# A change to a kernel

A Trainium2 kernel in raw Bass. Each change is traced through the code before it is run; then its result is given, and at the end why.

## The inputs

From the reference program:

~~~python
D_MODEL = 1024
BATCH = 1
SEQ = 1024
DEPTH = 1
DEC_BATCH = 8
DEC_SEQ = 16
PAST_LEN = 256
CHUNK = 64
Q_BLOCK = 128
SB_HEADS = 8
SB_HEAD_DIM = 64
SB_WIDTH = SB_HEADS * SB_HEAD_DIM
HG_HEADS = 4
HG_HEAD_DIM = 128
HG_WIDTH = HG_HEADS * HG_HEAD_DIM
MIX_WIDTH = SB_WIDTH + HG_WIDTH
IN_COLS = 3 * SB_WIDTH + 4 * HG_WIDTH
SPLITS = [SB_WIDTH, 2 * SB_WIDTH, 3 * SB_WIDTH, 3 * SB_WIDTH + HG_WIDTH,
          3 * SB_WIDTH + 2 * HG_WIDTH, 3 * SB_WIDTH + 3 * HG_WIDTH]
N_MEM = 256
MEM_HEADS = 4
MEM_HEAD_DIM = 128
MEM_WIDTH = MEM_HEADS * MEM_HEAD_DIM
D_FF = 4 * D_MODEL
EPS = 1e-6
kernel_name = 'hybrid_sb_hgrn2_stream_encoder'
_drawn_inputs = setup_inputs
def setup_inputs(seed: int = 0) -> dict:
    key = jax.random.key(seed)
    ks = jax.random.split(key, 24)
    def nrm(k, shape, scale):
        return jax.random.normal(k, shape, jnp.float32) * scale
    def gain(k, shape):
        return 1.0 + 0.02 * jax.random.normal(k, shape, jnp.float32)
    return {
        'x_prompt': nrm(ks[0], (BATCH, SEQ, D_MODEL), 1.0),
        'x_sample': nrm(ks[1], (DEC_BATCH, DEC_SEQ, D_MODEL), 1.0),
        'mem_prompt': nrm(ks[2], (BATCH, N_MEM, D_MODEL), 1.0),
        'cache_sb_k': nrm(ks[3], (DEPTH, DEC_BATCH, PAST_LEN, SB_HEADS, SB_HEAD_DIM), 1.0),
        'cache_sb_v': nrm(ks[4], (DEPTH, DEC_BATCH, PAST_LEN, SB_HEADS, SB_HEAD_DIM), 1.0),
        'state_hgrn': nrm(ks[5], (DEPTH, DEC_BATCH, HG_HEADS, HG_HEAD_DIM, HG_HEAD_DIM), 0.3),
        'cache_mem_k': nrm(ks[6], (DEPTH, DEC_BATCH, N_MEM, MEM_HEADS, MEM_HEAD_DIM), 1.0),
        'cache_mem_v': nrm(ks[7], (DEPTH, DEC_BATCH, N_MEM, MEM_HEADS, MEM_HEAD_DIM), 1.0),
        'lb_logits': nrm(ks[8], (DEPTH, HG_WIDTH), 0.5),
        'norm_mix': gain(ks[9], (DEPTH, D_MODEL)),
        'w_in': nrm(ks[10], (DEPTH, D_MODEL, IN_COLS), D_MODEL ** -0.5),
        'sb_gain': gain(ks[11], (DEPTH, SB_WIDTH)),
        'hg_gain': gain(ks[12], (DEPTH, HG_HEADS, HG_HEAD_DIM)),
        'w_out': nrm(ks[13], (DEPTH, MIX_WIDTH, D_MODEL), MIX_WIDTH ** -0.5),
        'norm_mem_q': gain(ks[14], (DEPTH, D_MODEL)),
        'norm_mem_kv': gain(ks[15], (DEPTH, D_MODEL)),
        'w_mq': nrm(ks[16], (DEPTH, D_MODEL, MEM_WIDTH), D_MODEL ** -0.5),
        'w_mk': nrm(ks[17], (DEPTH, D_MODEL, MEM_WIDTH), D_MODEL ** -0.5),
        'w_mv': nrm(ks[18], (DEPTH, D_MODEL, MEM_WIDTH), D_MODEL ** -0.5),
        'w_mo': nrm(ks[19], (DEPTH, MEM_WIDTH, D_MODEL), MEM_WIDTH ** -0.5),
        'norm_ffn': gain(ks[20], (DEPTH, D_MODEL)),
        'w_ffn1': nrm(ks[21], (DEPTH, D_MODEL, D_FF), D_MODEL ** -0.5),
        'w_ffn2': nrm(ks[22], (DEPTH, D_FF, D_MODEL), D_FF ** -0.5),
        'norm_final': gain(ks[23], (D_MODEL,)),
    }
def setup_inputs(seed=0):
    import zlib
    import numpy as np
    out = dict(_drawn_inputs(seed))
    spreads = {}
    factors = {'sb_gain': 4.648,
     'hg_gain': 8.0,
     'norm_mem_q': 8.0,
     'norm_mem_kv': 2.87,
     'norm_ffn': 3.711,
     'norm_final': 2.904}
    for name, (base, spread) in spreads.items():
        noise = np.random.default_rng([zlib.crc32(name.encode()), seed]).standard_normal(out[name].shape)
        drawn = base * np.exp(spread * noise) if base else spread * noise
        out[name] = __import__('jax').numpy.asarray(drawn.astype(out[name].dtype))
    for name, factor in factors.items():
        out[name] = (out[name] * factor).astype(out[name].dtype)
    return out
~~~

## The kernel

This version passes the check below. Parts that the changes do not touch are left out, as marked.

~~~python
from contextlib import ExitStack
import concourse.bass as bass
from concourse import mybir
F32 = mybir.dt.float32
F32R = mybir.dt.float32r
U8 = mybir.dt.uint8
ALU = mybir.AluOpType
ACT = mybir.ActivationFunctionType
AX_X = mybir.AxisListType.X
P = 128
D = 1024
KB = D // P
SEQ = 1024
NS, NQ = 8, 16
PAST = 256
NT = SEQ // P + 1
SMP = NT - 1
T = NT * P
TG = T // 3
SBW, HGW, MEMW = 512, 512, 512
HD = 64
PAIRS = SBW // P
HG_HEADS = HGW // P
NMEM = 256
MEM_HEADS = MEMW // P
# ... lines 26 to 59 left out
class Order:
    def __init__(self, eng, sem):
        self.eng, self.sem, self.n, self.it, self.per = eng, sem, 0, 0, 0
    def then(self, ins):
        ins.then_inc(self.sem, 1)
        self.n += 1
        self.eng.wait_ge(self.sem, self.it * self.per + self.n)
# ... lines 67 to 72 left out
def build(nc, a, o, stop=99):
    ctx = ExitStack()
    with ctx:
        def sb(name, shape, dt=F32, where=ctx):
            return where.enter_context(nc.sbuf_tensor("sbuf_" + name, shape, dt))
        def sem(name):
            return ctx.enter_context(nc.semaphore(name))
        PS = ctx.enter_context(nc.psum_tensor("PS", [P, 8, 512], F32))
        cst = sb("cst", [P, C_END])
        lvl = sb("lvl", [P, len(LEVELS) + 1, P], U8)
        ident = cst[:, C_ID:C_ID + P]
        with ExitStack() as alias:
            h_hi = sb("h_hi", [P, KB, T], F32R, where=alias)
            h_lo = sb("h_lo", [P, KB, T], F32R, where=alias)
# ... lines 87 to 96 left out
        with ExitStack() as heads:
            g_N3 = sb("g_N3", [P, T], where=heads)
            g_N = [sb(f"g_N{i}", [P, T], where=heads) for i in range(3)] + [g_N3]
            with ExitStack() as ph:
# ... lines 101 to 105 left out
                s_o = sb("s_o", [P, T], where=ph)
                s_E = [sb(f"s_E{i}", [P, 1024], where=ph) for i in range(3)]
                s_aT = sb("s_aT", [P, 2, 512], where=ph)
                s_cK = sb("s_cK", [P, 8, P], where=ph)
                s_cV = sb("s_cV", [P, 16, P], where=ph)
# ... lines 111 to 116 stand in the diff
                g_qT = sb("g_qT", [P, T], where=ph)
                g_kT = sb("g_kT", [P, T], where=ph)
# ... lines 119 to 133 left out
        with ExitStack() as ph0:
# ... lines 135 to 137 left out
            st = sb("st", [P, 3, NT], where=ph0)
            with ExitStack() as ph:
# ... lines 140 to 147 stand in the diff
                u_hi = sb("u_hi", [P, FB, T], F32R, where=ph)
                u_lo = sb("u_lo", [P, FB, T], F32R, where=ph)
                f_r = sb("f_r", [P, T], where=ph)
                f_s = xn[:].rearrange("p a b -> p (a b)")[:, 0:T]
        landed = [sem(f"landed{i}") for i in range(RAWS)]
        cut_hi = [sem(f"cut_hi{i}") for i in range(RAWS)]
        cut_lo = [sem(f"cut_lo{i}") for i in range(RAWS)]
        slot_free = [sem(f"slot_free{i}") for i in range(SLOTS)]
# ... lines 156 to 166 left out
        def cut_hi_unit(act, use, s):
# ... lines 168 to 170 left out
            act.activation(w_hi[s][:], raw[s % 2][:], ACT.Copy).then_inc(cut_hi[s % 2], 1)
        def cut_lo_unit(dve, use, s):
# ... lines 173 to 176 left out
            dve.tensor_tensor(w_lo[s][:], raw[s % 2][:], w_hi[s][:].bitcast(F32),
                              ALU.subtract).then_inc(cut_lo[s % 2], 1)
# ... lines 179 to 182 left out
        bar = sem("bar")
# ... lines 184 to 191 left out
        def ld(name):
            if name not in io:
                io[name] = sem("ld_" + name)
# ... lines 195 to 413 left out
        def norm_turn(pe, n, t):
            pe.wait_ge(N["xn"], n.base + t + 1)
            for half_ in range(2):
                if t >= 2 and norm_banks(n, t) < 4:
                    pe.wait_ge(N["lo"], 2 * (n.base + t - 2) + half_ + 1)
# ... lines 419 to 425 left out
                last.then_inc(N["tr"], 1)
# ... lines 427 to 429 left out
        def project(pe, s, bank, ntok=T, group=TG):
            for g in range(ntok // group):
                tok = slice(g * group, (g + 1) * group)
                out = PS[:, bank + g, 0:group]
                for kb in range(KB):
                    hi, lo = w_hi[s][:, kb * P:(kb + 1) * P], w_lo[s][:, kb * P:(kb + 1) * P]
# ... lines 436 to 439 left out
        grp = sem("grp")
        gev = sem("gev")
        def project_group(pe, s, use, g, index, bank, rotate, part=0, parts=1):
# ... lines 443 to 446 left out
            elif not isinstance(index, int) or 3 * index + g >= rotate:
                pe.wait_ge(gev, 3 * index + g - rotate + 1)
            tok = slice(g * TG, (g + 1) * TG)
            out = PS[:, bank, 0:TG]
            for kb in range(part * KB // parts, (part + 1) * KB // parts):
                hi, lo = w_hi[s][:, kb * P:(kb + 1) * P], w_lo[s][:, kb * P:(kb + 1) * P]
# ... lines 453 to 455 left out
            if part == parts - 1:
                last.then_inc(slot_free[s] if g == 2 else grp, 1)
        def copy_group(act, s, use, g, index, bank, dst, scale):
            if g == 2:
                projected(act, use, s)
            else:
                act.wait_ge(grp, 2 * index + g + 1)
            act.activation(dst[:, g * TG:(g + 1) * TG], PS[:, bank, 0:TG], ACT.Copy, scale=scale).then_inc(gev, 1)
# ... lines 464 to 469 left out
        dv_order, dv_chain = sem("dv_order"), []
# ... lines 471 to 474 left out
        sb_z = sem("sb_z")
        sb_abs, sb_ex, sb_ln = sem("sb_abs"), sem("sb_ex"), sem("sb_ln")
        sb_arg = sem("sb_arg")
        sb_a = sem("sb_a")
# ... lines 479 to 484 stand in the diff
        sb_kst = sem("sb_kst")
        sb_vst = [sem(f"sb_vst{i}") for i in range(2)]
        sb_ost = sem("sb_ost")
        steps = []
        for i in (4, 0, 5, 1, 6, None, 2, 7, 3):
            steps += [(i, first, min(4, i + 1 - first)) for first in reversed(range(0, i + 1, 4))] \
                if i is not None else [None]
        US = steps.index(None)
        UP = len(steps)
        UT = UP * PAIRS
        EVACS = 10
        EXTRA = {1: "E", 2: "K", 3: "c0", 5: "c1"}
        chunk_of = {}
        for u in range(UT):
            p, v = divmod(u, UP)
            for what in (["V"] if v == 0 else []) + ([EXTRA[v]] if v in EXTRA else []) + ["a"]:
                chunk_of[what, u if what == "a" else p] = len(chunk_of)
        def step_of(u):
            return steps[u % UP]
        def keys_of(u):
            return step_of(u)[2] * P if step_of(u) else PAST + NQ
        def diagonal(u):
            return step_of(u) is None or step_of(u)[1] + step_of(u)[2] == step_of(u)[0] + 1
        def last_of_out(u):
            return step_of(u) is None or step_of(u)[1] == 0
        def outs_before(u):
            return EVACS * (u // UP) + sum(1 if steps[v] else 2 for v in range(u % UP) if last_of_out(v))
        def z_of(u):
            return PS[:, 2 * (u % 2):2 * (u % 2) + 2, 0:keys_of(u)]
        def flat_of(u):
# ... lines 515 to 521 stand in the diff
                return [(HG_ORDER[n // 6], n // 2 % 3, n % 2, 2) for n in range(max(0, 2 * v - 1), min(24, 2 * v + 1))]
            before = sum(HALVES[:v])
            return [(n // 6, n // 2 % 3, n % 2, 2) for n in range(before, before + HALVES[v])]
        def next_index(p, s):
            return 3 * p + 3 + s if p + 1 < PAIRS else hg_index(0, s)
        def next_use(p, s):
            return unit_sb(p + 1, s) if p + 1 < PAIRS else unit(0, s)
        def cuts(u):
            p, v = divmod(u, UP)
            if p == PAIRS - 1:
# ... lines 532 to 544 left out
        def sb_pe(pe):
            def z(u):
# ... lines 547 to 552 left out
                if step_of(u):
                    i, first, n = step_of(u)
                    for hh in range(2):
                        rows = slice(HD * hh, HD * hh + HD)
# ... lines 557 to 566 left out
            def turned(what, at):
                pe.wait_ge(sb_te, chunk_of[what, at])
            def transposes(u):
# ... lines 570 to 575 left out
                if not step_of(u):
                    pe.wait_ge(sb_own, u // UP + 1)
# ... lines 578 to 585 left out
            def extra(u):
                p, v = divmod(u, UP)
                if v == 1:
                    turned("E", p)
                    pe.transpose(PS[:, 4, 0:P], s_k[p % 2][:, SEQ:T], ident)
                    pe.transpose(PS[:, 5, 0:P], s_v[:, SEQ:T], ident).then_inc(sb_tc, 1)
# ... lines 592 to 596 left out
                    eight(lambda t: s_cK[:, t, :], f"c{g}", p)
            def av(u):
                p, v = divmod(u, UP)
                pe.wait_ge(sb_te, chunk_of["a", u] + 1)
                vt = s_vt[p % 2]
                if diagonal(u):
                    pe.wait_ge(sb_o, outs_before(u))
                if step_of(u):
                    i, first, n = step_of(u)
                    for j in range(n):
                        for hh in range(2):
                            last = pe.matmul(PS[HD * hh:HD * hh + HD, 6, 0:P],
                                             vt[:, first + j, HD * hh:HD * hh + HD],
                                             s_aT[:, hh, j * P:(j + 1) * P],
                                             start=diagonal(u) and j == 0, stop=first == 0 and j == n - 1)
# ... lines 612 to 627 stand in the diff
                p, v = divmod(u, UP)
                late = u + 2 < UT and late_scores(u)
# ... lines 630 to 632 left out
                if ahead:
                    s, g, part, parts = fills(u)[0]
                    project_group(pe, s, next_use(p, s), g, next_index(p, s), 7, 1, part, parts)
                if u:
                    av(u - 1)
                if ahead:
                    z(u + 2)
                if v == 0:
                    pe.wait_ge(gev, 9 * p + 9)
                    eight(lambda t: s_v[:, t * P:(t + 1) * P], "V", p)
                extra(u)
                for n, (s, g, part, parts) in enumerate(fills(u)):
# ... lines 645 to 647 left out
                        project_group(pe, s, next_use(p, s), g, next_index(p, s), 7, 1, part, parts)
                    if late and not ahead and n == 0:
# ... lines 650 to 655 stand in the diff
                e, f = weights_of(u), flat_of(u)
                act.wait_ge(sb_z, u + 1)
# ... lines 658 to 670 left out
            def copy_out(u):
                n = step_of(u)[2] if step_of(u) else 3
# ... lines 673 to 678 stand in the diff
                    act.wait_ge(sb_vst[p % 2], 32 * (p // 2))
                act.activation(s_vt[p % 2][:, 0:SMP, :].rearrange("p (b t) c -> p b (t c)", b=2), PS[:, 4:6, :],
                               ACT.Copy).then_inc(sb_te, 1)
            def copy_extra(u):
                p, v = divmod(u, UP)
# ... lines 684 to 688 left out
                if v == 1:
                    act.activation(s_kt[:, SMP, :], PS[:, 4, 0:P], ACT.Copy)
                    act.activation(s_vt[p % 2][:, SMP, :], PS[:, 5, 0:P], ACT.Copy).then_inc(sb_te, 1)
                elif v == 2:
                    act.activation(s_kt[:, 0:SMP, :].rearrange("p (b t) c -> p b (t c)", b=2), PS[:, 4:6, :],
                                   ACT.Copy).then_inc(sb_te, 1)
                else:
                    g = (v - 3) // 2
                    act.activation(s_KT[:, 4 * g:4 * g + 4, 0:PAST],
                                   PS[:, 4:6, :].rearrange("p b c -> p (b c)").rearrange("p (s k) -> p s k", k=PAST),
                                   ACT.Copy).then_inc(sb_te, 1)
# ... lines 700 to 707 left out
            for u in range(UT):
                weights(u)
                if u % UP == 0:
                    copy_values(u // UP)
# ... lines 712 to 714 left out
                    copy_next(u)
                inside = not step_of(u) and u // UP < PAIRS - 1
# ... lines 717 to 722 stand in the diff
                if late:
                    explog(u + 2)
                for use, s in cuts(u):
# ... lines 726 to 728 left out
        def sb_dve(dve):
            od = in_order(dve)
            def exponent(u):
                n, e, z = keys_of(u), weights_of(u), z_of(u)
                w = P if step_of(u) else NQ
                tri, neg = (C_TRI, C_NEG) if step_of(u) else (C_TRI16, C_NEG16)
# ... lines 735 to 753 left out
            def prepare(p):
                dve.wait_ge(gev, 9 * p + 6)
                if p:
                    dve.wait_ge(sb_z, UP * (p - 1) + US + 1)
                for hh in range(2):
                    rows = slice(hh * HD, (hh + 1) * HD)
                    dve.tensor_copy(s_QB[rows, :, hh * NQ:(hh + 1) * NQ],
                                    s_q[p % 2][rows, SEQ:T].rearrange("p (s c) -> p s c", c=NQ))
                dve.tensor_copy(s_KT[:, :, PAST:PAST + NQ],
                                s_k[p % 2][:, SEQ:T].rearrange("p (s c) -> p s c", c=NQ)).then_inc(sb_prep, 1)
            def own(u):
                p = u // UP
                dve.wait_ge(sb_a, u + 1)
                if p:
                    dve.wait_ge(sb_tc, chunk_of["a", u - UP] + 1)
                for g in range(2):
                    ins = dve.tensor_tensor(s_own[:, g, :].rearrange("p (s c) -> p s c", c=NQ),
                                            weights_of(u)[:, g, PAST:PAST + NQ].unsqueeze(1).broadcast_to([P, NS, NQ]),
                                            cst[:, C_BLK + g * P:C_BLK + (g + 1) * P]
                                            .rearrange("p (s c) -> p s c", c=NQ), ALU.mult)
                ins.then_inc(sb_own, 1)
            def out(u):
                p = u // UP
                dve.wait_ge(sb_av, u + 1)
                if step_of(u):
                    i = step_of(u)[0]
                    if p:
# ... lines 781 to 786 stand in the diff
                    rows = slice(hh * HD, (hh + 1) * HD)
                    dve.tensor_copy(s_o[rows, SEQ:T].rearrange("p (s c) -> p s c", c=NQ),
                                    PS[rows, 6, 0:2 * P].rearrange("p (s c) -> p s c", c=32)
                                    [:, :, hh * NQ:(hh + 1) * NQ]).then_inc(sb_o, 1)
            for u in range(UT):
                exponent(u)
                if u >= 2 and last_of_out(u - 2):
                    out(u - 2)
                if u % UP == 2:
                    prepare(u // UP)
                if not step_of(u):
                    own(u)
                for use, s in cuts(u - 1) if u else ():
                    cut_lo_unit(dve, use, s)
            for u in (UT - 2, UT - 1):
                if last_of_out(u):
                    out(u)
        names = ("tcap tln karg k cum tr i gcap gln gsp gsig gate darg dexp ql lvl pred "
                 "ecum qe kdarg kdexp kd kdt im u s o sout oh sq ms lr rs eg x s0 el st_x st_s st_z").split()
        G = {n: sem("hg_" + n) for n in names}
# ... lines 807 to 835 left out
        M = {n: sem("mem_" + n) for n in
# ... lines 837 to 848 left out
        def hg_pe(pe):
            def values_first(h, cs):
                pe.wait_ge(gev, hg_copied(h, 2))
                for c in cs:
                    t0, t1 = thirds[c]
                    if h:
                        pe.wait_ge(G["s"], SMP * h)
# ... lines 856 to 862 left out
                    last.then_inc(G["tr"], 1)
            def mem_norm():
                pe.wait_ge(G["lr"], LASTH)
                for t in range(2):
                    pe.wait_ge(M["xn"], t + 1)
                    for half_ in range(2):
# ... lines 869 to 872 left out
                        last.then_inc(M["tr"], 1)
            def mem_kv(j):
# ... lines 875 to 880 left out
                for kb in range(KB):
                    hi, lo = w_hi[s][:, kb * P:(kb + 1) * P], w_lo[s][:, kb * P:(kb + 1) * P]
# ... lines 883 to 1029 left out
        def hg_act(act):
# ... lines 1031 to 1045 left out
            def values(h, cs):
                if h:
                    act.wait_ge(G["o"], 2 * h)
                for c in cs:
                    t0, t1 = thirds[c]
# ... lines 1051 to 1399 left out
        def add_out(tag):
            return sem(f"{tag}_y"), sem(f"{tag}_add")
# ... lines 1402 to 1438 left out
        def out_dve(dve, sems, round0, nkb, norm, banks=(4, 5, 6, 7), scaled=lambda dve, p, t: None,
# ... lines 1440 to 1443 left out
            for p in range(passes):
# ... lines 1445 to 1466 left out
                        norm_step(dve, norm, t)
                for s in pass_slots(p):
# ... lines 1469 to 1478 stand in the diff
                pe.wait_ge(G["oh"], 2 * HG_HEADS)
            if p == 0 and t == 1:
# ... lines 1481 to 1485 left out
        def wo_first(act, p):
            if p == 0:
# ... lines 1488 to 1490 left out
                for k in (4, 5, 6):
                    act.activation(h_hi[:, k, :], flat_row(r_lo, k), ACT.Copy).then_inc(M["hr"], 1)
                act.wait_ge(G["x"], HG_HEADS)
                act.activation(h_hi[:, 7, :], g_out[:], ACT.Copy).then_inc(M["hr"], 1)
        def wo_after(dve, p, t):
            if p == 0 and t == 4:
                hg_scaled(dve, LASTH)
            if p == 0 and t in (5, 6, 7):
                dve.wait_ge(M["hr"], t)
                dve.tensor_tensor(h_lo[:, t - 1, :], flat_row(r_lo, t - 1), h_hi[:, t - 1, :].bitcast(F32),
                                  ALU.subtract).then_inc(M["lr"], 1)
            if p == 1 and t == 0:
                dve.wait_ge(M["hr"], 8)
                dve.tensor_tensor(h_lo[:, 7, :], g_out[:], h_hi[:, 7, :].bitcast(F32), ALU.subtract).then_inc(M["lr"], 1)
# ... lines 1505 to 1507 left out
                dve.wait_ge(M["pow"], 1)
                return m_st[:, 1, t:t + 1]
# ... lines 1510 to 1516 stand in the diff
        c_V = [tiles_of(r_lo[:, 6:8, :]), tiles_of(r_hi[:, 6:8, :])]
        c_KT = tiles_of(r_hi[:, 4:6, :])
        units_c = [(hd, t, min(2, SMP - t) or 1) for hd in range(MEM_HEADS) for t in range(0, NT, 2)]
        UH = len(units_c) // MEM_HEADS
        NU = len(units_c)
        CZ = (0, 1, 6)
        def zbank(n, nt):
            return PS[:, CZ[n % 3], 0:nt * NMEM]
        def c_P(n):
            return c_w[:, n % 3, :] if n % 3 < 2 else cst[:, C_TRI:C_TRI + 2 * NMEM]
        def c_PT(n):
            return gain[:, (n % 2) * 2 * NMEM:(n % 2 + 1) * 2 * NMEM]
# ... lines 1529 to 1532 left out
        def stat(i, n):
            hd, t, nt = units_c[n]
            return c_st[:, i, hd * NT + t:hd * NT + t + nt]
        def ogroup(n):
            hd, t, nt = units_c[n]
# ... lines 1538 to 1541 left out
        def mq_pe(pe):
            for n, (j, g) in enumerate(MQ):
                if g == 0:
                    wait_unit(pe, unit(R_MQ, j), j)
                pe.wait_ge(N["lo"], 2 * (n_mq.base + 3 * g + 3))
# ... lines 1547 to 1551 left out
                for kb in range(KB):
                    hi, lo = w_hi[j][:, kb * P:(kb + 1) * P], w_lo[j][:, kb * P:(kb + 1) * P]
# ... lines 1554 to 1556 left out
                last.then_inc(slot_free[j] if g == 2 else grp, 1)
                if n < 2:
                    norm_turn(pe, n_mq, NT - 2 + n)
        def mq_copy(act, n):
# ... lines 1561 to 1563 left out
            else:
                act.wait_ge(grp, MQ_GRP + n + 1)
            act.activation(c_q[:, j, g * TG:(g + 1) * TG], mq_bank(n), ACT.Copy).then_inc(c_ev, 1)
        def mq_between(act, t):
            if t == NT - 2:
                mq_copy(act, 0)
        def mq_act(act):
# ... lines 1571 to 1592 stand in the diff
            def z(n):
                hd, t, nt = units_c[n]
                if n >= 3:
                    pe.wait_ge(CN["ex"], n - 2)
                if t < SMP:
                    for j in range(nt):
                        last = pe.matmul(zbank(n, nt)[:, j * NMEM:(j + 1) * NMEM],
                                         c_q[:, hd, (t + j) * P:(t + j + 1) * P], c_kT[:, hd, :],
                                         start=True, stop=True)
                    last.then_inc(CN["z"], 1)
# ... lines 1603 to 1613 stand in the diff
                pe.wait_ge(ld_K[hd % 2], 16 * (hd // 2) + 16)
                if k:
                    pe.wait_ge(CN["ke"], k)
                for j in range(4):
                    last = pe.transpose(PS[:, 7, j * P:(j + 1) * P], c_K[hd % 2][:, 4 * (k % 4) + j, :], ident)
                last.then_inc(CN["kt"], 1)
            def transposes(n):
# ... lines 1621 to 1654 stand in the diff
            keys(0)
            z(1)
            keys(1)
# ... lines 1658 to 1665 stand in the diff
                    av(n - 1)
                transposes(n)
            av(NU - 1)
        def cross_act(act):
            def ex(n):
                act.wait_ge(CN["nb"], 2 * n + 2)
                if n >= 3:
                    act.wait_ge(CN["tr"], n - 2)
                nt = units_c[n][2]
                for j in range(nt):
                    cols = slice(j * NMEM, (j + 1) * NMEM)
                    ins = act.activation(c_P(n)[:, cols], zbank(n, nt)[:, cols], ACT.Exp,
                                         bias=stat(1, n)[:, j:j + 1], scale=P ** -0.5,
                                         accum_out=stat(2, n)[:, j:j + 1])
                ins.then_inc(CN["ex"], 1)
            def keys(k):
                act.wait_ge(CN["kt"], k + 1)
                if k % 4 == 0 and k:
                    act.wait_ge(CN["z"], k // 4 * UH)
                act.activation(c_KT[:, 4 * (k % 4):4 * (k % 4) + 4, :].rearrange("p b c -> p (b c)"), PS[:, 7, :],
                               ACT.Copy).then_inc(CN["ke"], 1)
# ... lines 1687 to 1700 stand in the diff
            ex(1)
            for n in range(NU):
                if key_chunk(n) is not None:
# ... lines 1704 to 1723 stand in the diff
            od.then(dve.memset(c_QB[:], 0.0))
            def queries(hd):
# ... lines 1726 to 1733 stand in the diff
                dve.reduce_max(stat(0, n), zbank(n, nt).rearrange("p (t c) -> p t c", t=nt), AX_X)\
                   .then_inc(CN["nb"], 1)
                dve.wait_ge(CN["nb"], 2 * n + 1)
                dve.tensor_scalar(stat(1, n), stat(0, n), -(P ** -0.5), None, ALU.mult).then_inc(CN["nb"], 1)
                if t == SMP and hd + 1 < MEM_HEADS:
                    queries(hd + 1)
# ... lines 1740 to 1748 stand in the diff
            for n in range(NU):
                nt = units_c[n][2]
                dve.wait_ge(CN["ex"], n + 1)
                dve.reciprocal(stat(3, n), stat(2, n)).then_inc(CN["p"], 1)
                dve.wait_ge(CN["p"], 2 * n + 1)
                w = c_P(n)[:, 0:nt * NMEM].rearrange("p (t c) -> p t c", t=nt)
                dve.tensor_tensor(w, w, stat(3, n).unsqueeze(2).broadcast_to([P, nt, NMEM]), ALU.mult)\
                   .then_inc(CN["p"], 1)
                if n + 2 < NU:
# ... lines 1758 to 1764 left out
        f_rl, f_hi, f_sq, f_lo, f_y, f_add = (sem("f_" + x) for x in ("rl", "hi", "sq", "lo", "y", "add"))
        f_third = sem("f_third")
# ... lines 1767 to 1783 left out
        def ff_pe(pe):
            def third(g, b, c):
# ... lines 1786 to 1789 left out
                for kb in range(KB):
                    hi, lo = w_hi[b][:, kb * P:(kb + 1) * P], w_lo[b][:, kb * P:(kb + 1) * P]
# ... lines 1792 to 1798 left out
            normed = lambda tiles: pe.wait_ge(N["lo"], 2 * (n_ff.base + tiles))
# ... lines 1800 to 1914 left out
        xl = [sem(f"x_in{t}") for t in range(NT)]
# ... lines 1916 to 1936 left out
        def _(sp):
# ... lines 1938 to 1956 left out
            for t in range(NT):
                src = a["x_prompt"][t * P:(t + 1) * P, :] if t < SMP else a["x_sample"]
                sp.dma_start(X[:, t, :], src).then_inc(xl[t], 16)
                if t == 0:
                    sp.dma_start(ident, a["cst"][:, C_ID:C_ID + P]).then_inc(ld("id"), 16)
# ... lines 1962 to 1966 left out
            sp.dma_start(c_q[:, 0, 0:(len(LEVELS) + 1) * P], a["lvl"].rearrange("p n c -> p (n c)")).then_inc(ld("cst"), 16)
# ... lines 1968 to 1974 left out
            def store_o(p):
                sp.dma_start(mixT[p * P:(p + 1) * P, :], s_o[:]).then_inc(sb_ost, 16)
            sp.wait_ge(bar, ENGINES * B_MIX)
            for p in range(PAIRS):
# ... lines 1979 to 1982 left out
                if p:
                    sp.wait_ge(sb_av, UP * (p - 1) + US + 1)
                sp.dma_start(s_cV[:], cache_tiles(a["cache_sb_v"], col)).then_inc(sb_cV, 16)
                if p:
                    sp.wait_ge(sb_o, EVACS * p)
                    store_o(p - 1)
                sp.wait_ge(sb_te, chunk_of["V", p] + 1)
                sp.dma_start(o["vp"].rearrange("(t p) c -> p t c", p=P)[:, :, col:col + P],
                             s_vt[p % 2][:, 0:SMP, :]).then_inc(sb_vst[p % 2], 16)
                sp.wait_ge(sb_te, chunk_of["E", p] + 1)
                sp.dma_start(o["vs"][:, col:col + P], s_vt[p % 2][:, SMP, :]).then_inc(sb_vst[p % 2], 16)
                sp.dma_start(o["ks"][:, col:col + P], s_kt[:, SMP, :]).then_inc(sb_kst, 16)
                sp.wait_ge(sb_te, chunk_of["K", p] + 1)
                sp.dma_start(o["kp"].rearrange("(t p) c -> p t c", p=P)[:, :, col:col + P],
                             s_kt[:, 0:SMP, :]).then_inc(sb_kst, 16)
                sp.wait_ge(sb_tc, chunk_of["c0", p] + 1)
                sp.dma_start(s_cK[:], cache_tiles(a["cache_sb_k"], col)[:, 8:16, :]).then_inc(sb_cK, 16)
                if p + 2 < PAIRS:
# ... lines 2001 to 2003 left out
                elif p + 2 == PAIRS:
# ... lines 2005 to 2007 left out
                else:
                    hg_unit(0, 0)
                    hg_unit(1, 1)
                    hg_unit(1, 2)
                    hg_unit(1, 3)
            sp.wait_ge(sb_o, EVACS * PAIRS)
            store_o(PAIRS - 1)
            sp.wait_ge(bar, ENGINES * B_SB)
            def store_x(h):
                sp.wait_ge(G["x"], h + 1)
# ... lines 2018 to 2022 left out
            for h in range(HG_HEADS):
# ... lines 2024 to 2042 left out
                if h == LASTH - 1:
# ... lines 2044 to 2047 left out
                    sp.wait_ge(sb_ost, 16 * PAIRS)
                    for k in range(4):
                        sp.dma_start(flat_row(r_lo, k), mixT[k * P:(k + 1) * P, :]).then_inc(M["rows"], 16)
# ... lines 2051 to 2053 left out
                sp.wait_ge(G["s"], h * SMP + SMP)
# ... lines 2055 to 2077 left out
            for stored in sb_vst:
                sp.wait_ge(stored, 16 * PAIRS)
            sp.wait_ge(sb_kst, 32 * PAIRS)
# ... lines 2081 to 2087 left out
            sp.wait_ge(N["tr"], 2 * (n_mq.base + NT))
# ... lines 2089 to 2217 left out
~~~

## The check

Each version is built for the chip and then run in the instruction-level simulator with its race detector on. The run must end, and the outputs must be finite and agree with the reference within bounds. A version can fail by a data race, a semaphore race, a deadlock, NaN or inf, wrong values, a read of memory that it has not written, or a refusal by the build. The simulator fills memory that was never written with NaN and refuses most reads of bytes that still belong to an earlier tile. The race detector takes semaphore waits and drains, with what follows from them, as order. Queue order serves between TensorE's matmuls and transposes, except in the row-tile case below; on another engine it does not order a compute instruction's write after an earlier compute instruction's read, whatever the distance. It also counts as data races, when nothing orders them, two engines on one PSUM bank and 32-partition quadrant, reads included; two matmuls from different row tiles of one tiling mode into one bank and quadrant; and two Pool instructions in which different Q7 cores both read or both write the same 16 partitions, the cores being counted from each operand's start partition. A wait on an engine's compute instruction covers its earlier compute instructions. Most reads of SBUF or PSUM bytes last written under another tensor's name are refused, padding included.

## Change 1, to the kernel above

~~~diff
--- before.py
+++ after.py
@@ -111,6 +111,7 @@
                 s_KT = sb("s_KT", [P, NS, PAST + NQ], where=ph)
                 s_QB = sb("s_QB", [P, NS, 32], where=ph)
                 s_own = sb("s_own", [P, 2, P], where=ph)
+                s_tok = sb("s_tok", [P, 2 * P], where=ph)
                 s_rst = sb("s_rst", [P, 1024], where=ph)
                 s_sum = sb("s_sum", [P, 2], where=ph)
             with ExitStack() as ph:
@@ -140,8 +141,7 @@
                 c_q = sb("c_q", [P, MEM_HEADS, T], where=ph)
                 c_kT = sb("c_kT", [P, MEM_HEADS, NMEM], where=ph)
                 c_v = sb("c_v", [P, 2, MEMW], where=ph)
-                c_QB = sb("c_QB", [P, 4 * 3 * NQ], where=ph)
-                c_tok = sb("c_tok", [P, 2 * P], where=ph)
+                c_QB = sb("c_QB", [P, T], where=ph)
                 c_w = sb("c_w", [P, 2, 2 * NMEM], where=ph)
                 c_st = sb("c_st", [P, 4, MEM_HEADS * NT], where=ph)
             with ExitStack() as ph:
@@ -479,6 +479,7 @@
         sb_tc, sb_te = sem("sb_tc"), sem("sb_te")
         sb_av = sem("sb_av")
         sb_o = sem("sb_o")
+        sb_tk, sb_tn = sem("sb_tk"), sem("sb_tn")
         sb_prep = sem("sb_prep")
         sb_own = sem("sb_own")
         sb_cK, sb_cV = sem("sb_cK"), sem("sb_cV")
@@ -515,7 +516,7 @@
             return s_E[u % 3][:, 0:2 * keys_of(u)]
         def weights_of(u):
             return flat_of(u).rearrange("p (h n) -> p h n", h=2)
-        HALVES = (1, 2, 2, 1, 1, 1, 1, 2, 2, 0, 2, 2, 1)
+        HALVES = (1, 2, 2, 1, 1, 1, 1, 2, 2, 1, 1, 2, 1)
         def fills(u):
             p, v = divmod(u, UP)
             if p == PAIRS - 1:
@@ -612,16 +613,18 @@
                 else:
                     pe.wait_ge(sb_cV, 16 * p + 16)
                     for g in range(2):
-                        o_ = PS[:, 6, g * P:(g + 1) * P]
-                        w = s_aT[:, g, :]
-                        pe.matmul(o_, vt[:, SMP, :], w[:, 2 * P:3 * P], start=True, stop=False,
-                                  skip_group_check=True)
-                        for s in range(4):
-                            for kt in range(2):
-                                last = pe.matmul(o_[:, s * 32:(s + 1) * 32], s_cV[:, 8 * g + 2 * s + kt, :],
-                                                 w[:, kt * P + s * 32:kt * P + (s + 1) * 32],
-                                                 start=False, stop=kt == 1, skip_group_check=True)
+                        for kt in range(3):
+                            for s in range(4):
+                                v_ = s_cV[:, 8 * g + 2 * s + kt, :] if kt < 2 else vt[:, SMP, :]
+                                last = pe.matmul(PS[32 * s:32 * s + 32, 6, (2 + g) * P:(3 + g) * P],
+                                                 s_aT[:, g, kt * P + s * 32:kt * P + (s + 1) * 32], v_,
+                                                 start=kt == 0, stop=kt == 2)
                 last.then_inc(sb_av, 1)
+            def sample_turn(p):
+                pe.wait_ge(sb_tk, p + 1)
+                for g in range(2):
+                    last = pe.transpose(PS[:, 6, g * P:(g + 1) * P], s_tok[:, g * P:(g + 1) * P], ident)
+                last.then_inc(sb_tn, 1)
             z(0)
             z(1)
             for u in range(UT):
@@ -650,6 +653,8 @@
                         z(u + 2)
                 if len(fills(u)) < 2:
                     transposes(u)
+                if v == US + 1:
+                    sample_turn(p)
             av(UT - 1)
         def sb_act(act):
             def explog(u, between=None):
@@ -673,6 +678,11 @@
                 act.wait_ge(sb_tc, chunk_of["a", u] + 1)
                 act.wait_ge(sb_av, u)
                 act.activation(s_aT[:, :, 0:n * P], PS[:, 4:6, 0:n * P], ACT.Copy).then_inc(sb_te, 1)
+            def tokens(u):
+                act.wait_ge(sb_av, u + 1)
+                if u // UP:
+                    act.wait_ge(sb_tn, u // UP)
+                act.activation(s_tok[:], PS[:, 6, 2 * P:4 * P], ACT.Copy).then_inc(sb_tk, 1)
             def copy_values(p):
                 act.wait_ge(sb_tc, chunk_of["V", p] + 1)
                 if p >= 2:
@@ -717,6 +727,8 @@
                 if u + 2 < UT and not late:
                     explog(u + 2, u if inside else None)
                 copy_extra(u)
+                if u % UP == US + 1:
+                    tokens(u - 1)
                 if not behind and not inside:
                     copy_next(u)
                 copy_out(u)
@@ -781,6 +793,7 @@
                         dve.wait_ge(sb_ost, 16 * p)
                     dve.tensor_copy(s_o[:, i * P:(i + 1) * P], PS[:, 6, 0:P]).then_inc(sb_o, 1)
                     return
+                dve.wait_ge(sb_tn, p + 1)
                 if p:
                     dve.wait_ge(sb_ost, 16 * p)
                 for hh in range(2):
@@ -1469,10 +1482,8 @@
                     cut_lo_unit(dve, unit(round0 + p // 2 + 1, s), s)
         WO, MO = (6, 7, 4, 5), (7, 4, 5, 6)
         def mo_ready(pe, p, t):
-            if p == 0 and t == 2:
-                sample_turn(pe, NU - 1)
-            if p == 0 and t in (0, 2, SMP):
-                pe.wait_ge(CN["lo"], len(ogroups) - 2 + (0, 2, SMP).index(t))
+            if p == 0 and t < 3:
+                pe.wait_ge(CN["lo"], len(ogroups) - 2 + t)
         def wo_ready(pe, p, t):
             if p == 0 and t == 0:
                 pe.wait_ge(M["lr"], 4)
@@ -1510,7 +1521,7 @@
         c_ev = sem("c_ev")
         MQ_GRP = 2 * (3 * PAIRS + 4 * HG_HEADS)
         CN = {n: sem("c_" + n) for n in
-              "z nb ex p tr te av hi lo kt ke QB tk tn".split()}
+              "z nb ex p tr te av hi lo kt ke QB".split()}
         ld_K, ld_V = ([sem(f"c_ld{x}{i}") for i in range(2)] for x in "KV")
         tiles_of = lambda rows: rows.rearrange("p a b -> p (a b)")[:, 0:2 * NS * P].rearrange("p (b c) -> p b c", c=P)
         c_K = [tiles_of(xn[:]), tiles_of(r_lo[:, 4:6, :])]
@@ -1571,22 +1582,6 @@
             for n in range(1, len(MQ)):
                 mq_copy(act, n)
         ogroups = [(hd, t0, min(4, NT - t0)) for hd in range(MEM_HEADS) for t0 in (0, 4, 8)]
-        def is_sample(n):
-            return 0 <= n < NU and units_c[n][1] == SMP
-        def group_out(grp, n):
-            hd, t0, nt = ogroups[grp]
-            if t0 == SMP:
-                return PS[:, 2 + n % 2, 0:2 * P].rearrange("p (s c) -> p s c", c=32)[:, :, 0:NQ]
-            return PS[:, 4 + grp % 3, 0:nt * P]
-        def group_h(x, grp):
-            hd, t0, nt = ogroups[grp]
-            y = x[:, hd, t0 * P:(t0 + nt) * P]
-            return y.rearrange("p (s c) -> p s c", c=NQ) if t0 == SMP else y
-        def sample_turn(pe, n):
-            pe.wait_ge(CN["tk"], units_c[n][0] + 1)
-            for g in range(2):
-                last = pe.transpose(PS[:, 2 + n % 2, g * P:(g + 1) * P], c_tok[:, g * P:(g + 1) * P], ident)
-            last.then_inc(CN["tn"], 1)
         def cross_pe(pe):
             pe.wait_ge(c_ev, 9)
             pe.wait_ge(M["in"], 64)
@@ -1603,11 +1598,9 @@
                     return
                 pe.wait_ge(CN["ke"], 4 * hd + 4)
                 pe.wait_ge(CN["QB"], hd + 1)
-                for b in range(2):
-                    for j in range(4):
-                        at, s = (3 * j + b) * NQ, 2 * j + b
-                        last = pe.matmul(zbank(n, 1)[32 * j:32 * j + 32, :], c_QB[:, at:at + 32],
-                                         c_KT[:, 2 * s:2 * s + 2, :], start=b == 0, stop=b == 1)
+                for s in range(NS):
+                    last = pe.matmul(zbank(n, 1), c_QB[:, s * P:(s + 1) * P], c_KT[:, 2 * s:2 * s + 2, :],
+                                     start=s == 0, stop=s == NS - 1)
                 last.then_inc(CN["z"], 1)
             def keys(k):
                 hd = k // 4
@@ -1621,34 +1614,30 @@
                 pe.wait_ge(CN["p"], 2 * n + 2)
                 if n >= 2:
                     pe.wait_ge(CN["te"], n - 1)
-                if is_sample(n - 2):
-                    pe.wait_ge(CN["lo"], 3 * units_c[n - 2][0] + 3)
                 for j in range(2 * units_c[n][2]):
                     last = pe.transpose(PS[:, 2 + n % 2, j * P:(j + 1) * P], c_P(n)[:, j * P:(j + 1) * P], ident)
                 last.then_inc(CN["tr"], 1)
             def av(n):
                 hd, t, nt = units_c[n]
                 grp = hd * 3 + t // 4
-                if t % 4 == 0 and t < SMP and hd:
-                    pe.wait_ge(CN["lo"], grp - 2)
+                if t % 4 == 0 and grp >= 2:
+                    pe.wait_ge(CN["lo"], grp - 1)
                 pe.wait_ge(CN["te"], n + 1)
                 if t < SMP:
                     for j in range(nt):
-                        out = PS[:, 4 + grp % 3, (t % 4 + j) * P:(t % 4 + j + 1) * P]
+                        out = PS[:, 4 + grp % 2, (t % 4 + j) * P:(t % 4 + j + 1) * P]
                         for kt in range(2):
                             last = pe.matmul(out, c_v[:, kt, hd * P:(hd + 1) * P],
                                              c_PT(n)[:, (2 * j + kt) * P:(2 * j + kt + 1) * P],
                                              start=kt == 0, stop=kt == 1)
                 else:
-                    out = PS[:, 2 + n % 2, 2 * P:4 * P]
+                    out = PS[:, 4 + grp % 2, 0:P]
                     pe.wait_ge(ld_V[hd % 2], 16 * (hd // 2) + 16)
-                    for g in range(2):
+                    for s in range(NS):
+                        sc = slice(s * NQ, (s + 1) * NQ)
                         for kt in range(2):
-                            for j in range(4):
-                                s = 4 * g + j
-                                last = pe.matmul(out[32 * j:32 * j + NQ, g * P:(g + 1) * P],
-                                                 c_PT(n)[:, kt * P + s * NQ:kt * P + (s + 1) * NQ],
-                                                 c_V[hd % 2][:, 2 * s + kt, :], start=kt == 0, stop=kt == 1)
+                            last = pe.matmul(out[:, sc], c_V[hd % 2][:, 2 * s + kt, :],
+                                             c_PT(n)[:, kt * P:(kt + 1) * P][:, sc], start=kt == 0, stop=kt == 1)
                 last.then_inc(CN["av"], 1)
             z(0)
             pe.wait_ge(c_ev, len(MQ))
@@ -1658,8 +1647,6 @@
             for n in range(NU):
                 if n + 2 < NU:
                     z(n + 2)
-                if is_sample(n - 2):
-                    sample_turn(pe, n - 2)
                 if key_chunk(n) is not None:
                     keys(key_chunk(n))
                 if n:
@@ -1687,14 +1674,10 @@
             def high(n):
                 grp = ogroup(n)
                 if grp is not None:
-                    if is_sample(n):
-                        act.wait_ge(CN["tn"], units_c[n][0] + 1)
-                    else:
-                        act.wait_ge(CN["av"], n + 1)
-                    act.activation(group_h(h_hi, grp), group_out(grp, n), ACT.Copy).then_inc(CN["hi"], 1)
-            def tokens(n):
-                act.wait_ge(CN["av"], n + 1)
-                act.activation(c_tok[:], PS[:, 2 + n % 2, 2 * P:4 * P], ACT.Copy).then_inc(CN["tk"], 1)
+                    hd, t0, nt = ogroups[grp]
+                    act.wait_ge(CN["av"], n + 1)
+                    act.activation(h_hi[:, hd, t0 * P:(t0 + nt) * P], PS[:, 4 + grp % 2, 0:nt * P],
+                                   ACT.Copy).then_inc(CN["hi"], 1)
             keys(0)
             ex(0)
             keys(1)
@@ -1704,20 +1687,15 @@
                     keys(key_chunk(n))
                 if n + 2 < NU:
                     ex(n + 2)
-                if is_sample(n - 2):
-                    high(n - 2)
                 act.wait_ge(CN["tr"], n + 1)
                 if n >= 2:
                     act.wait_ge(CN["av"], n - 1)
                 w = 2 * P * units_c[n][2]
                 act.activation(c_PT(n)[:, 0:w], PS[:, 2 + n % 2, 0:w], ACT.Copy).then_inc(CN["te"], 1)
-                if is_sample(n - 1):
-                    tokens(n - 1)
-                elif n:
+                if n:
                     high(n - 1)
                 if n in (2, 4, 6, 8):
                     cut_hi_unit(act, unit(R_MO, n // 2 - 1), n // 2 - 1)
-            tokens(NU - 1)
             high(NU - 1)
         def cross_dve(dve):
             od = in_order(dve)
@@ -1726,8 +1704,8 @@
                 if hd:
                     dve.wait_ge(CN["z"], hd * UH)
                 dve.wait_ge(c_ev, len(MQ) - MEM_HEADS + 1 + hd)
-                dve.tensor_copy(c_QB[:].rearrange("p (j b c) -> p j b c", j=4, c=NQ)[:, :, 0:3:2, :],
-                                c_q[:, hd, SEQ:T].rearrange("p (j b c) -> p j b c", j=4, c=NQ)).then_inc(CN["QB"], 1)
+                dve.tensor_copy(c_QB[:].rearrange("p (s c) -> p s c", c=P + NQ)[:, :, 0:NQ],
+                                c_q[:, hd, SEQ:T].rearrange("p (s c) -> p s c", c=NQ)).then_inc(CN["QB"], 1)
             def bias(n):
                 hd, t, nt = units_c[n]
                 dve.wait_ge(CN["z"], n + 1)
@@ -1740,9 +1718,11 @@
             def low(n):
                 grp = ogroup(n)
                 if grp is not None:
+                    hd, t0, nt = ogroups[grp]
                     dve.wait_ge(CN["hi"], grp + 1)
-                    dve.tensor_tensor(group_h(h_lo, grp), group_out(grp, n), group_h(h_hi, grp).bitcast(F32),
-                                      ALU.subtract).then_inc(CN["lo"], 1)
+                    dve.tensor_tensor(h_lo[:, hd, t0 * P:(t0 + nt) * P], PS[:, 4 + grp % 2, 0:nt * P],
+                                      h_hi[:, hd, t0 * P:(t0 + nt) * P].bitcast(F32), ALU.subtract)\
+                       .then_inc(CN["lo"], 1)
             queries(0)
             bias(0)
             bias(1)
~~~

### Trace

1. Hunks in order.
- `s_tok` [P, 256] F32 is added in the stick-breaking scope (1 KiB per partition).
- `c_QB` grows from 192 to T=1152 columns and `c_tok` goes: 768+1024 bytes become 4608.
- Semaphores `sb_tk`, `sb_tn` are added.
- `HALVES[9]`, `HALVES[10]` go from 0, 2 to 1, 1.
- The sample branch of `sb_pe.av` becomes token-major in bank 6, columns 256 to 511, with `sample_turn(p)` transposing into columns 0 to 255.
- `tokens` is added on ACT, with its call, and a `sb_tn` wait on DVE.
- `mo_ready` waits differently. The `tk`/`tn` semaphores and helpers of the cross phase go.
- Cross `z` sums eight matmuls. `transposes` loses a wait, `av` uses banks `4 + grp % 2`, and `high`, `low` and `queries` are rewritten.

2. Step table. `steps` takes 2 for i=4, 1 for 0, 2 for 5, 1 for 1, 2 for 6, then None, so US=8. Then 1, 2, 1 give UP=13. EVACS is 8 outputs plus 2 sample halves, 10. Old and new `HALVES` both sum to 18. `before` at v=9 is 13, so n=13 = (s 2, g 0, part 1) moves from v=10 to v=9. Its part 0, n=12, still runs at v=8, and n=14 stays at v=10. The bodies of `copy_next`, `cuts`, `ahead` and `late_scores` are partly left out. In the printed lines the group order is unchanged, and one fill at v=9 sends `transposes(9)` through `if len(fills(u)) < 2`.

3. Are the new sample matmuls correct? For g=0, kt=0, s=0..3: the output is 32 partitions at 32s, lhsT `s_aT[:, g, kt*P + s*32 : ...]` is [128, 32], and rhs is [128, 128]. kt=0 and 1 take `s_cV[:, 8g+2s+kt]`; kt=2 takes `vt[:, SMP, :]` with weights at 256+32s. These are the old products with operands exchanged. Four groups are open at once in one bank, but in four quadrants. The Trainium skill's PSUM page says a first matmul clears written bits for the bank times the quadrants written, and groups in different quadrants are independent. g=1's start clears g=0's bits only after g=0's kt=2, and data stays. All have K=128, so there are no differing row tiles. Does dropping `skip_group_check` matter? Each group opens with kt=0 and stops with kt=2 over one identical region, so no group stops on a partial region as before.

4. Layout back. `s_tok` row 32s+q, column g*128+c, is transposed into `PS[c, 6, g*P + 32s+q]`. DVE reads `PS[rows, 6, 0:2*P]` as (s c) with c=32, slice hh*16: sequence 4g+s, head hh, query. It matches. All 128 rows and both column blocks are written before `tokens` reads them, and `s_tok` is written whole before its transposes.

5. Bank 6 ordering, p=0. PE at u=9 runs `av(8)`, which waits `sb_o` for `outs_before(8)`=8, so earlier outputs are evacuated. ACT at u=9 waits `sb_av` 9 and copies. PE waits `sb_tk` 1 and transposes. DVE `out(8)` at its u=10 waits `sb_tn` 1 and adds 2 to `sb_o`. PE at u=10 runs `av(9)`, step (2,0,3), diagonal, waiting for `outs_before(9)`=10. The chain orders every pair on the bank: ACT read, PE write, DVE read, PE write. At p=3 it is `sb_tk` 4, `sb_tn` 4, `sb_o` 40.

6. `s_tok` reuse: `tokens` of p waits `sb_tn` at least p, which is the previous pair's transposes. Closed.

7. Can the new waits cycle? PE blocks at the end of u=9 on `sb_tk`. ACT before `tokens(8)` at u=9 has `weights(9)`, perhaps `explog(11)`, and `copy_extra(9)`. `explog(11)` waits `sb_z` 12; z(11) is issued on PE at u=9 before `sample_turn`. v=9 is not among the extra chunks. DVE blocks on `sb_tn` in iteration 10 only after `exponent(10)`. ACT's u=9 needs exponent(9), and at most exponent(10) if the single `s_rst` is shared; both precede `out(8)`. At p=3, v=9 has fills n=17 and 18. The second may wait on `gev` from ACT's `copy_next`, behind `tokens`; `tokens` needs av(8), which PE issues earlier in the same turn, and `sb_tn` 3, the previous pair's transposes. No cycle in the printed lines.

8. Cross scores. `c_QB` viewed with c=144 has 8 segments; segment s starts at 144s, which is column 16s of block s (128s+16s). Block s is zero elsewhere from `memset(c_QB[:], 0.0)`, which covers the grown width. Eight matmuls over [128, 256] with start at s=0 put sequence s in rows 16s..16s+15 and add zeros elsewhere. Later heads overwrite the same columns after `CN["z"]` reaches hd*5. Keys are guarded by `CN["ke"]` 4*hd+4. Correct.

9. Cross values, n=4: grp=2, bank 4, columns 16s. Each s has kt=0 start then kt=1, closed before the next s, so clearing bits loses nothing. `c_PT` columns kt*128+16s hold that sequence's probabilities. Output is [channel, token], contiguous, matching `h_hi[:, hd, t0*P:...]` with nt=1.

10. Banks 4 and 5 over groups. The wait is `if t % 4 == 0 and grp >= 2`, at t=0, 4, 8, for `lo` at least grp-1, meaning group grp-2 is finished. Unit 4 (grp 2) waits 1, unit 5 (grp 3) waits 2, unit 19 (grp 11) waits 10. `lo` follows `hi` on ACT, so both readers are covered. `low`'s call site is left out. If it trails by two units, unit 5, whose av runs in PE turn 6, needs low(3) from DVE turn 5; nothing there waits on PE turn 6.

11. The removed wait in `transposes`: banks 2 and 3 now carry only probability transposes, read by ACT before `te`, and `CN["te"]` n-1 covers unit n-2. Nothing else reads them.

12. `mo_ready`: t=0, 1, 2 wait 10, 11, 12. If passes rotate `MO = (7, 4, 5, 6)` by t, bank 4 at t=1 was last used by grp 10 (`lo` 11) and bank 5 at t=2 by grp 11 (`lo` 12). Tiles 0 to 3 need groups up to 9, covered by 10. Tiles 4 to 7 and 8 come after 12. Bank 6 held scores, whose readers precede the transposes PE already waited for. The rotation itself is left out.

13. Space and aliasing. The first scope grows 1 KiB. The cross tensors sum to 18432+4096+4096+4608+4096+576=35904 bytes, with `c_w` and `c_st` shifted 2816. The totals cannot be formed because other allocations are left out. The printed neighbour scope holds `u_hi`, `u_lo` (each FB*4608) and `f_r`, which may well be larger; FB is not printed. `c_kT` and `c_v`, filled early, do not move.

14. Weighing. No printed line yields a fault. The riskiest new access is PE's transposes into bank 6 between ACT's and DVE's reads, closed by `pe.wait_ge(sb_tk, p + 1)` and `dve.wait_ge(sb_tn, p + 1)`, with `pe.wait_ge(sb_o, outs_before(u))` behind. Remaining doubt lies in unseen space totals, the effect of shifted cross tensors, and hidden `fills` handling. The forecast is a pass.

Verdict before the run: it passes the check (chance of passing: 82 in 100).

### Result

The version passed the check. It also gave the right result on a Trainium2 chip.

## Why change 1 passed

A near version failed with a data race:

~~~text
PsumBankConflict: PSUM bank conflict (core 0): PE WRITE(PS) and the earlier DVE READ(PS) both use PSUM bank 6, partitions 0-31, and nothing orders them: the earlier instruction is DVE instruction #111 and engine PE is only synchronized with DVE instructions through #110.
Prior Instruction I-13814 : DVE TensorCopy wait:S[sb_av]>=8 out=[dt.float32@sbuf_s_o_set+768:[[1152, 128], [1, 128]]] in=[dt.float32@PS_set+3072:[[4096, 128], [1, 128]]]  update:S[sb_o]++1
[cut]
~~~

From that version to this one (the hunks that bear on the fault; 11 others are left out):

~~~diff
--- before.py
+++ after.py
@@ -510,5 +510,5 @@
             return step_of(u) is None or step_of(u)[1] == 0
         def outs_before(u):
-            return EVACS * (u // UP) + sum(1 for v in range(u % UP) if steps[v] and last_of_out(v))
+            return EVACS * (u // UP) + sum(1 if steps[v] else 2 for v in range(u % UP) if last_of_out(v))
         def z_of(u):
             return PS[:, 2 * (u % 2):2 * (u % 2) + 2, 0:keys_of(u)]
@@ -601,7 +601,7 @@
                 pe.wait_ge(sb_te, chunk_of["a", u] + 1)
                 vt = s_vt[p % 2]
+                if diagonal(u):
+                    pe.wait_ge(sb_o, outs_before(u))
                 if step_of(u):
-                    if diagonal(u):
-                        pe.wait_ge(sb_o, outs_before(u))
                     i, first, n = step_of(u)
                     for j in range(n):
@@ -613,6 +613,4 @@
                 else:
                     pe.wait_ge(sb_cV, 16 * p + 16)
-                    if p:
-                        pe.wait_ge(sb_os, 2 * p)
                     for g in range(2):
                         for kt in range(3):
~~~

The riskiest place is the start of the sample matmuls in bank 6. Without a wait, those of u=8 could begin while DVE is still copying the output of u=7 out of the same bank. `if diagonal(u):` followed by `pe.wait_ge(sb_o, outs_before(u))` stands before the branch, and `diagonal` is true for a `None` step, so PE waits. For p=0, `outs_before(8)` is 5 (outputs end at v=1, 2, 4, 5, 7), and the fifth increment comes from that copy.

The near version had this wait inside `if step_of(u):`. After the common `sb_te` wait, its sample branch waited only on `sb_cV` and, `if p:`, on `sb_os`. The message names a DVE copy waiting `sb_av>=8`, reading `PS_set+3072` (bank 6) into `s_o` at 768, which is i=6, u=7. The PE write is cut off; in the printed lines, PE's next write to bank 6 after the matmuls of u=7 is the first sample matmul, on partitions 0-31.

Deciding rule, from the PSUM skill page and the message: order is needed per bank and quadrant, so disjoint columns do not help. After the matmuls, `sb_av`, `sb_tk`, `sb_tn` and the next diagonal wait (7, counting two sample halves) order ACT, PE, DVE and PE.

The trace in hindsight. Step 5 decided it, by the right wait with wrong numbers. It says "`outs_before(8)`=8"; outputs end at v=1, 2, 4, 5, 7, so it is 5. It says "`outs_before(9)`=10"; it is 5+2=7. For p=3 "`sb_o` 40" should be 30+7=37. The order it draws still holds, since the fifth increment is u=7's copy and the seventh is the second sample half. Step 14 ranks the later transposes as riskiest, while the near version broke at the sample matmuls before them.

Step 2 names only v=9 for `if len(fills(u)) < 2`, but the old count of 0 took that path too; for p below 3 the call that moves there is at v=10, where the fills drop from 2 to 1. Steps 2, 7, 10, 12 and 13 rested partly on left-out lines; step 7's shared `s_rst` order was a guess. The pass settles the space total, the moved cross tensors and the feared cycle for this build; the chip's result was right too.

To carry over. When a branch starts writing a PSUM bank that another engine still empties, check that the wait on the last evacuation stands before that branch, and recount its threshold, even where the columns differ.
